# A change to a kernel

A Trainium2 kernel in Tile. Each change is traced through the code before it is run; then its result is given, and at the end why.

## The inputs

From the reference program:

~~~python
D_MODEL = 1024
BATCH = 1
SEQ = 256
DEPTH = 2
DEC_BATCH = 8
DEC_SEQ = 16
PAST_LEN = 256
CHUNK = 64
HEAD_DIM = 64
N_MIXERS = 2
A_HEADS = 16
A_LEFT_CHUNKS = 8
A_REL_CLIP = 128
B_Q_HEADS = 16
B_KV_HEADS = 4
B_WINDOW = 128
B_LEFT_CHUNKS = B_WINDOW // CHUNK
D_FF = 2816
ROPE_THETA = 10000.0
LN_EPS = 1e-5
DEEPNORM_ALPHA = (2.0 * DEPTH) ** 0.25
DEEPNORM_BETA = (8.0 * DEPTH) ** -0.25
N_A_LAYERS = (DEPTH + 1) // 2
N_B_LAYERS = DEPTH // 2
kernel_name = "streaming_chunkband_sinkswa_macaron_step"
_drawn_inputs = setup_inputs
def setup_inputs(seed: int = 0) -> dict:
    key = jax.random.key(seed)
    ks = jax.random.split(key, 16)
    f32 = jnp.float32
    def nrm(k, shape, scale):
        return scale * jax.random.normal(k, shape, f32)
    la = min(A_LEFT_CHUNKS * CHUNK, PAST_LEN)
    lb = min(B_WINDOW, PAST_LEN)
    qkv_b_cols = (B_Q_HEADS + 2 * B_KV_HEADS) * HEAD_DIM
    return {
        "x_prompt": nrm(ks[0], (BATCH, SEQ, D_MODEL), 1.0),
        "x_sample": nrm(ks[1], (DEC_BATCH, DEC_SEQ, D_MODEL), 1.0),
        "cache_a_k": nrm(ks[2], (N_A_LAYERS, DEC_BATCH, la, A_HEADS, HEAD_DIM), 1.0),
        "cache_a_v": nrm(ks[3], (N_A_LAYERS, DEC_BATCH, la, A_HEADS, HEAD_DIM), 1.0),
        "cache_b_k": nrm(ks[4], (N_B_LAYERS, DEC_BATCH, lb, B_KV_HEADS, HEAD_DIM), 1.0),
        "cache_b_v": nrm(ks[5], (N_B_LAYERS, DEC_BATCH, lb, B_KV_HEADS, HEAD_DIM), 1.0),
        "ln_g": 1.0 + nrm(ks[6], (DEPTH, 3, D_MODEL), 0.02),
        "ln_b": nrm(ks[7], (DEPTH, 3, D_MODEL), 0.02),
        "w_ffn_in": nrm(ks[8], (DEPTH, 2, D_MODEL, 2 * D_FF), D_MODEL ** -0.5),
        "w_ffn_down": nrm(ks[9], (DEPTH, 2, D_FF, D_MODEL), DEEPNORM_BETA * D_FF ** -0.5),
        "w_qkv_a": nrm(ks[10], (N_A_LAYERS, D_MODEL, 3 * A_HEADS * HEAD_DIM), D_MODEL ** -0.5),
        "w_o_a": nrm(ks[11], (N_A_LAYERS, A_HEADS * HEAD_DIM, D_MODEL),
                     DEEPNORM_BETA * (A_HEADS * HEAD_DIM) ** -0.5),
        "rel_bias_a": nrm(ks[12], (N_A_LAYERS, A_HEADS, 2 * A_REL_CLIP + 1), 0.5),
        "w_qkv_b": nrm(ks[13], (N_B_LAYERS, D_MODEL, qkv_b_cols), D_MODEL ** -0.5),
        "w_o_b": nrm(ks[14], (N_B_LAYERS, B_Q_HEADS * HEAD_DIM, D_MODEL),
                     DEEPNORM_BETA * (B_Q_HEADS * HEAD_DIM) ** -0.5),
        "sinks_b": nrm(ks[15], (N_B_LAYERS, B_Q_HEADS), 1.0),
    }
def setup_inputs(seed=0):
    import zlib
    import numpy as np
    out = dict(_drawn_inputs(seed))
    spreads = {}
    factors = {'sinks_b': 8.0}
    for name, (base, spread) in spreads.items():
        noise = np.random.default_rng([zlib.crc32(name.encode()), seed]).standard_normal(out[name].shape)
        drawn = base * np.exp(spread * noise) if base else spread * noise
        out[name] = __import__('jax').numpy.asarray(drawn.astype(out[name].dtype))
    for name, factor in factors.items():
        out[name] = (out[name] * factor).astype(out[name].dtype)
    return out
~~~

## The kernel

This version passes the check below. Parts that the changes do not touch are left out, as marked.

~~~python
import math
from contextlib import ExitStack
import numpy as np
import concourse.bass as bass
import concourse.tile as tile
from concourse import mybir
from concourse.masks import make_identity
from concourse._compat import with_exitstack
F32 = mybir.dt.float32
F32R = mybir.dt.float32r
AF = mybir.ActivationFunctionType
ALU = mybir.AluOpType
AX = mybir.AxisListType
PSUM = bass.MemoryType.PSUM
P = 128
D = 1024
KC = D // P
T = 384
NT = T // P
SEQ = 256
DB, DS = 8, 16
PAST = 256
HD = 64
# ... lines 24 to 30 stand in the diff
WINB = 128
ALPHA = 4.0 ** 0.25
EPS = 1e-5
SCALE = HD ** -0.5
NEG = -3.0e38
WARM = 2
@with_exitstack
def encoder_step(ctx, tc, a, o):
    nc = tc.nc
    const = ctx.enter_context(tc.tile_pool(name="const", bufs=1))
    xp = ctx.enter_context(tc.tile_pool(name="xp", bufs=1))
    gp = ctx.enter_context(tc.tile_pool(name="gp", bufs=1))
    stp = ctx.enter_context(tc.tile_pool(name="stp", bufs=4))
    wr = ctx.enter_context(tc.tile_pool(name="wr", bufs=3))
    ps = ctx.enter_context(tc.tile_pool(name="ps", bufs=8, space=PSUM))
    ident = const.tile([P, P], F32, name="ident")
    make_identity(nc, ident)
    mhalf = const.tile([P, 1], F32, name="mhalf")
    nc.gpsimd.memset(mhalf, -0.5)
# ... lines 50 to 70 stand in the diff
                    w = slice(c.start * P, c.stop * P)
                    nc.sync.dma_start(raw[:, w], a["w_first"][k, :, w])
                split(xTf[:, k].rearrange("p (t q) -> p t q", q=P), xh[:, :, k], xl[:, :, k])
# ... lines 74 to 104 stand in the diff
        nc.gpsimd.dma_start(gb[:, 1, :], a["ln_b"][layer, n].partition_broadcast(P))
        return gb
    def to_xT(t):
        for h in range(2):
            pt = bank()
            for j in range(4):
                nc.tensor.transpose(
                    out=pt[:, j * P:(j + 1) * P],
                    in_=x[:, t, (4 * h + j) * P:(4 * h + j + 1) * P],
                    identity=ident,
                )
            split(
                pt.rearrange("p (j q) -> p j q", q=P),
# ... lines 118 to 123 stand in the diff
        for h in range(2):
            sl = slice(h * 512, (h + 1) * 512)
            nc.vector.scalar_tensor_tensor(
                z[:, sl], z[:, sl], alpha, acc[h], op0=ALU.mult, op1=ALU.add
            )
            nc.vector.bn_stats(st[:, h, :], z[:, sl])
        mv = stp.tile([P, 2], F32, name="mv")
        nc.vector.bn_aggr(mv, st.rearrange("p a b -> p (a b)"))
        ve = stp.tile([P, 1], F32, name="ve")
        nc.vector.tensor_scalar(ve, mv[:, 1:2], eps, None, op0=ALU.add)
        rstd = stp.tile([P, 1], F32, name="rstd")
        nc.gpsimd.tensor_tensor(rstd, ve, mhalf, op=ALU.pow)
        for h in range(2):
            sl = slice(h * 512, (h + 1) * 512)
            nc.vector.scalar_tensor_tensor(
                z[:, sl], z[:, sl], mv[:, 0:1], gb[:, 0, sl], op0=ALU.subtract, op1=ALU.mult
            )
            if final and t < NT - 1 and h:
                nc.scalar.mul(z[:, sl], z[:, sl], rstd)
                nc.gpsimd.tensor_tensor(z[:, sl], z[:, sl], gb[:, 1, sl], op=ALU.add)
            else:
                nc.vector.scalar_tensor_tensor(
                    z[:, sl], z[:, sl], rstd, gb[:, 1, sl], op0=ALU.mult, op1=ALU.add
                )
            if final:
# ... lines 149 to 172 stand in the diff
            def gated(hf, gate, up, name):
                sg = tp.tile(list(hf.shape), F32, name=name)
                nc.scalar.activation(sg, gate, AF.Silu)
                nc.vector.tensor_tensor(hf, sg, up, op=ALU.mult)
            def in_chunk(j):
# ... lines 178 to 200 stand in the diff
                    q = slice(t * P, (t + 1) * P)
                    pt = bank()
                    for j in range(2):
                        nc.tensor.transpose(out=pt[:, j * P:(j + 1) * P], in_=hf[:, j, :], identity=ident)
                    with tc.high_priority(offset=30):
                        for j in range(2):
                            split(pt[:, j * P:(j + 1) * P], hs[j][0][:, q], hs[j][1][:, q])
                last = None
                for t in range(NT):
                    flush(t)
                    pk = bank()
                    pv = pk.rearrange("p (s f) -> p s f", s=4)
# ... lines 213 to 223 stand in the diff
                    if last:
                        turn(*last)
                    last = t, hf
                for wn in ws:
                    W.done(wn)
                yield
                turn(*last)
# ... lines 231 to 250 stand in the diff
                    W.done(wn)
                for j in range(2):
                    hf = tp.tile([P, T], F32, name="hf")
                    gated(hf, pks[2 * j], pks[2 * j + 1], "sg")
                    hs[j] = hp.tile([P, T], F32R, name="hh"), hp.tile([P, T], F32R, name="hl")
                    split(hf, hs[j][0], hs[j][1])
            if first:
                opening()
                with tc.issue_after(hold(hs[1])):
# ... lines 260 to 281 stand in the diff
                    if h == 1:
                        flush(t - 1)
                    for j in range(NF - NTAIL, NF):
                        down(j, ws[j], t, h)
                        if t == NT - 1 and h == 1:
# ... lines 287 to 292 stand in the diff
        )
    class Flow:
        def __init__(self, room, width):
            self.room, self.width, self.clock = room, width, 0.0
            self.waiting, self.active, self.done = [], [], set()
        def add(self, needs, takes, unit):
            self.waiting.append((needs, takes, unit))
        def fits(self, takes):
            return all(
                sum(e[2].get(r, 0) for e in self.active) + n <= self.room[r] for r, n in takes.items()
            )
        def step(self, e):
            said = next(e[1], None)
            if said is None:
# ... lines 307 to 312 left out
        def pump(self):
            moved = False
            for e in list(self.active):
                if e[0] <= self.clock and e[4] <= self.done and self.fits(e[3]):
                    self.step(e)
                    moved = True
            for w in list(self.waiting):
                if len(self.active) >= self.width:
                    break
                if w[0] <= self.done and self.fits(w[1]):
                    self.waiting.remove(w)
                    e = [0.0, w[2], {}, {}, set()]
                    self.active.append(e)
                    self.step(e)
# ... lines 327 to 331 left out
        def until(self, *what):
            while not set(what) <= self.done:
                if not self.pump():
                    able = [
                        e for e in self.active
                        if e[4] <= self.done and self.fits({r: n for r, n in e[3].items() if r != "bank"})
# ... lines 338 to 340 left out
                    self.step(e)
    class Mixer:
        def __init__(self, kind, stack):
            self.kind = kind
            self.mp = stack.enter_context(tc.tile_pool(name=f"mp{kind}", bufs=1))
            self.m1 = stack.enter_context(tc.tile_pool(name=f"mo{kind}", bufs=1))
            self.m2 = stack.enter_context(tc.tile_pool(name=f"mq{kind}", bufs=2))
            self.m3 = stack.enter_context(tc.tile_pool(name=f"mr{kind}", bufs=3))
            self.m4 = stack.enter_context(tc.tile_pool(name=f"ms{kind}", bufs=4))
            self.oTp = self.mp.tile([P, KC, SEQ], F32, name=f"oTp{kind}")
            self.whole = set(range(KC))
            self.oTs = self.mp.tile([P, KC, P], F32, name=f"oTs{kind}")
            room = {"bank": 6, "kt": 2, "vc": 3, "s": 4, "bt": 4, "pT": 3, "ob": 2}
            if kind == "b":
                room = {"bank": 6, "sp": 3, "s": 3, "pTp": 2, "pT": 2, "qr": 2}
            self.flow = Flow(room, 6 if kind == "a" else 7)
            self.x_read = False
        def prompt_unit(self, c, qT, kT, v_of, heads, mask_of):
            masks = [mask_of(h) for h in heads]
            yield 0, 2.1, {"bt": 2}, {"bank": 2, "s": 2}
            pks = [bank(), bank()]
            for r in range(2):
                w = slice(64 * r, 64 * r + 64)
                nc.tensor.matmul(pks[r][:, 0:256], qT[w, 128:256], kT[w, 0:256], start=True, stop=True)
            for r in range(2):
                w = slice(64 * r, 64 * r + 64)
                nc.tensor.matmul(pks[r][:, 256:384], qT[w, 0:128], kT[w, 0:128], start=True, stop=True)
            ss = []
            for r in range(2):
                h = heads[r]
                s = self.m4.tile([P, T], F32, name="s")
                nm = stp.tile([P, 2], F32, name="nm")
                scores(s[:, 0:256], pks[r][:, 0:256], masks[r], nm[:, 0:1])
                scores(s[:, 256:384], pks[r][:, 256:384], masks[r][:, 128:256], nm[:, 1:2])
                sm = stp.tile([P, 2], F32, name="sm")
                for i, w in enumerate((slice(0, 256), slice(256, 384))):
# ... lines 377 to 381 left out
                for i, w in enumerate((slice(0, 256), slice(256, 384))):
                    nc.vector.tensor_scalar(s[:, w], s[:, w], rc[:, i:i + 1], None, op0=ALU.mult)
                ss.append(s)
            self.flow.done.add(("sc", c))
            yield 0.65, 2.45, {"bank": 2, "s": 2}, {"bank": 2, "pT": 2}
            pTs = []
            for r in range(2):
                pt = bank()
                for i, j in enumerate((2, 0, 1)):
                    nc.tensor.transpose(
                        out=pt[:, i * P:(i + 1) * P], in_=ss[r][:, j * P:(j + 1) * P], identity=ident
                    )
                pT = self.m3.tile([P, T], F32, name="pT")
                nc.scalar.copy(pT[:, :T], pt[:, :T])
                pTs.append(pT)
            yield 0.65, 0.455, {"bank": 2, "pT": 2}, {"bank": 1}
            po = bank()
            for r in range(2):
                w = slice(64 * r, 64 * r + 64)
                nc.tensor.matmul(po[w, 0:256], v_of(0, heads[r]), pTs[r][:, 0:256], start=True, stop=False)
            for r in range(2):
                w = slice(64 * r, 64 * r + 64)
# ... lines 404 to 407 left out
        def put_prompt(self, c, po):
            self.flow.clock += 0.65
            if self.x_read:
                self.split_prompt(c, po)
            else:
                nc.scalar.copy(self.oTp[:, c], po)
            self.flow.done.add(("p", c))
        def split_prompt(self, c, o):
            self.whole.discard(c)
            split(o.rearrange("p (t q) -> p t q", q=P), xh[:, 0:2, c], xl[:, 0:2, c])
# ... lines 418 to 427 stand in the diff
            for t, ks in [(t, ks) for ks in halves for t in range(2)] + [(2, ks) for ks in halves]:
                if t == 2:
                    self.flow.until(*samples[ks[0] // 4::2])
                    w = slice(ks[0], ks[0] + 4)
                    split(self.oTs[:, w], xh[:, 2, w], xl[:, 2, w])
                if ks[0] == 0:
                    accs[t] = [bank(), bank()]
                for k in ks:
                    if t == 0:
# ... lines 437 to 439 left out
                        ws[k] = W.take()
                    project(k, ws[k], t)
                    if t == 2:
                        W.done(ws[k])
                    self.flow.slot(1.3)
                if ks[0]:
                    with tc.high_priority(offset=5):
                        layer_norm(t, accs[t], ALPHA, EPS, gb, False)
                else:
# ... lines 449 to 462 stand in the diff
                for t in range(NT):
                    if first:
                        flush(t)
                    for i in range(KC // per):
                        if first and 2 * i == KC // per:
                            flush(t + 1)
                        products(i, t)
                        if whole and t == NT - 1:
                            W.done(ws[i])
                    each(t, acc[t])
                if not whole:
                    for wn in ws:
                        W.done(wn)
                return
            for i in range(KC // per):
                ws.append(W.take())
                for t in range(NT):
                    products(i, t)
                W.done(ws[i])
            for t in range(NT):
                each(t, acc[t])
    def mixer_a():
        with ExitStack() as st:
# ... lines 486 to 488 left out
            v = m.mp.tile([P, NT, D], F32, name="va")
# ... lines 490 to 494 left out
            def v_half(g):
                c = slice(512 * g, 512 * g + 512)
                def keep(t, acc):
                    nc.scalar.copy(v[:, t, c], acc)
                    nc.scalar.dma_start(o["av"][t, :, c], v[:, t, c])
                m.natural(512, keep, first=g == 0)
                flow.done.add(("v", g))
            def mask_of(h):
                bt = m.m4.tile([P, SEQ], F32, name="bt")
                nc.sync.dma_start(bt, a["bias_p"][h])
                return bt
            def qk(c):
                if c >= 2:
# ... lines 508 to 520 stand in the diff
                            flow.slot(1.95)
                    W.done(wn)
                    if s == 0:
                        qT = m.m2.tile([P, SEQ], F32, name="qTa")
                        nc.scalar.mul(qT, pk[:, 0:SEQ], SCALE)
                        pv = pk[:, SEQ:T].rearrange("p (b q) -> p b q", q=DS)
                        nc.scalar.mul(qbd[0:64, c, :, 0:DS], pv[0:64], SCALE)
                        nc.scalar.mul(qbd[64:P, c, :, DS:2 * DS], pv[64:P], SCALE)
                    else:
                        kT = m.m2.tile([P, T], F32, name="kTa")
                        nc.scalar.copy(kT, pk[:, :T])
                        nc.scalar.dma_start(o["akT"][c], kT)
                        nc.scalar.copy(kTs[:, c, :], pk[:, SEQ:T])
                        flow.done.add(("qk", c))
                        units[c] = qT, kT
            units = {}
            def prompt(c):
                qT, kT = units[c]
# ... lines 539 to 541 left out
            def sample(b, g):
# ... lines 543 to 552 left out
                pk = bank()
                for j in range(4):
                    nc.tensor.matmul(
                        pk[32 * j:32 * j + 32, 0:n], qbd[:, 4 * g + j, b, :], kt[:, j, :], start=True, stop=True
                    )
                s = m.m4.tile([P, T], F32, name="s")
                nm = stp.tile([P, 1], F32, name="nms")
                scores(s[:, :n], pk[:, :n], bs[:, g, :], nm)
# ... lines 561 to 565 left out
                pt = bank()
                for i in range(2):
                    nc.tensor.transpose(out=pt[:, i * P:(i + 1) * P], in_=s[:, i * P:(i + 1) * P], identity=ident)
                nc.tensor.transpose(out=pt[0:DS, PAST:PAST + P], in_=s[:, PAST:n], identity=ident)
                pT = m.m3.tile([P, T], F32, name="pT")
                nc.scalar.copy(pT[:, :PAST], pt[:, :PAST])
                nc.scalar.copy(pT[0:DS, PAST:PAST + P], pt[0:DS, PAST:PAST + P])
                yield 0.35, 1.78, {"vc": 1, "bank": 1, "pT": 1}, {"bank": 1, "ob": 1}
                po = bank()
                for i in range(3):
                    for j in range(4):
                        w = slice(i * P + 32 * j, i * P + 32 * j + 32)
                        d = slice(j * P, (j + 1) * P)
# ... lines 579 to 589 left out
                pv = pq[:, :P].rearrange("p (j r q) -> p j r q", j=4, r=2)
                w = slice(b * DS, b * DS + DS)
                for r in range(2):
                    e = slice(64 * r, 64 * r + 64)
                    nc.scalar.copy(m.oTs[e, 4 * g:4 * g + 4, w], pv[e, :, r, :])
                flow.done.add(("s", b, g))
            def add_p(c):
                flow.add({("qk", c), ("v", c // 4)}, {"bt": 2}, prompt(c))
            def add_s(b, g):
                flow.add({("qk", max(4 * g - 1, 0))}, {"kt": 1}, sample(b, g))
# ... lines 600 to 629 left out
    def mixer_b(sunk):
        with ExitStack() as st:
# ... lines 632 to 663 left out
            def keys(t, acc):
# ... lines 665 to 667 left out
                pt = bank()
# ... lines 669 to 684 left out
            def queries(t, c, acc):
# ... lines 686 to 690 left out
                pt = bank()[:, 0:HD * nh]
# ... lines 692 to 706 left out
            def prompt(c):
                g = c // 4
                pks = [bank(), bank()]
# ... lines 710 to 738 left out
                for h, js in enumerate(((0, 1, 2, 4), (3, 5))):
                    pt = bank()
                    for i, j in enumerate(js):
                        nc.tensor.transpose(
                            out=pt[:, i * P:(i + 1) * P], in_=sp[:, j * P:(j + 1) * P], identity=ident
                        )
                    nc.scalar.copy(
                        pT[:, 4 * h:4 * h + len(js)].rearrange("p j r q -> p (j r q)"), pt[:, 0:len(js) * P]
# ... lines 747 to 749 left out
                for t, js in enumerate((slice(0, 4), slice(4, 6))):
                    for r in range(2):
                        w = slice(64 * r, 64 * r + 64)
# ... lines 753 to 763 left out
            def sample(b, g):
                pk = bank()[:, 0:2 * n].rearrange("p (i k) -> p i k", i=2)
                for i in range(2):
                    for r in range(2):
                        w = slice(64 * r, 64 * r + 64)
                        nc.tensor.matmul(
                            pk[w, i, :], qs[w, g, b + i].rearrange("p j q -> p (j q)"), kc[w, b + i, g, :],
# ... lines 771 to 773 left out
                nc.vector.tensor_reduce(nm, pk, axis=AX.X, op=ALU.max, negate=True)
# ... lines 775 to 777 left out
                for i in range(2):
                    nc.scalar.activation(
                        s[:, i], pk[:, i], AF.Exp, bias=nm[:, i:i + 1], accum_out=sm[:, i:i + 1]
# ... lines 781 to 783 left out
                nc.vector.tensor_tensor(sm, sm, es, op=ALU.add)
                rc = stp.tile([P, 2], F32, name="rc")
                nc.vector.reciprocal(rc, sm)
                for i in range(2):
                    nc.vector.tensor_scalar(s[:, i], s[:, i], rc[:, i:i + 1], None, op0=ALU.mult)
                yield 0.5, 3.5, {"bank": 1, "s": 1}, {"bank": 1, "pT": 1}
                pt = bank()
                for i in range(2):
                    nc.tensor.transpose(out=pt[:, i * P:(i + 1) * P], in_=s[:, i, 0:P], identity=ident)
                for i in range(2):
                    nc.tensor.transpose(
                        out=pt[0:DS, (2 + i) * P:(3 + i) * P], in_=s[:, i, P:n], identity=ident
                    )
                pT = m.m2.tile([P, 512], F32, name="pT")
                nc.scalar.copy(pT[:, 0:2 * P], pt[:, 0:2 * P])
                nc.vector.tensor_copy(pT[0:DS, 2 * P:], pt[0:DS, 2 * P:])
                yield 0.45, 0.7, {"bank": 1, "pT": 1}, {"bank": 1}
                po = bank()[:, 0:P].rearrange("p (i m) -> p i m", i=2)
                for i in range(2):
                    for l in range(2):
                        for r in range(2):
                            w = slice(64 * r, 64 * r + 64)
                            u = slice((2 * l + i) * P + 64 * r, (2 * l + i) * P + 64 * r + 64)
                            d = slice(P * g + 64 * r, P * g + 64 * r + 64)
# ... lines 808 to 811 left out
                for i in range(2):
                    w = slice((b + i) * DS, (b + i) * DS + DS)
                    nc.scalar.copy(m.oTs[:, 4 * g:4 * g + 4, w], po[:, i, :].rearrange("p (j q) -> p j q", q=DS))
                flow.done.add(("s", b, g))
            def add_p(c):
                flow.add({("k", 0), ("k", 1), ("q", 0, c), ("q", 1, c)}, {"bank": 2, "sp": 1}, prompt(c))
            def add_s(b, g):
                flow.add({("k", 2)} | {("q", 2, 4 * g + j) for j in range(4)}, {"bank": 1, "s": 1}, sample(b, g))
            def take_q(t, acc):
                flow.add(set(), {"qr": 1}, queries(t, 0, acc))
            def take_kv(t, acc):
                flow.add(set(), {"qr": 1}, keys(t, acc[:, 0:KVB * HD]))
                nc.scalar.copy(v[:, t, :], acc[:, KVB * HD:])
                if t >= 1:
                    nc.scalar.dma_start(o["bv"][t - 1], v[:, t, :])
            def take_q2(t, acc):
                flow.waiting.insert(t, (set(), {"qr": 1}, queries(t, 4, acc)))
            m.natural(512, take_q, first=True)
# ... lines 830 to 840 left out
            m.finish(gb, [("s", b, g) for b in range(0, DB, 2) for g in range(2)])
    order = ffn_order(0, 0)
    w = a["w_qk_a"]
    for g in range(2):
        order += [a["w_v_a"][g, i] for i in range(KC // 2)]
        order += [w[s, c] for c in range(4 * g, 4 * g + 4) for s in range(2)]
    order += [a["w_o_a"][k] for k in range(KC)]
    order += ffn_order(0, 1) + ffn_order(1, 0)
    order += [a["w_qkv_b"][c, i] for c in range(3) for i in range(KC // 2)]
# ... lines 850 to 865 stand in the diff
        mixer_a()
    ffn(0, 1, 2)
    ffn(1, 0, 0)
    mixer_b(sunk)
    ffn(1, 1, 2, final=True)
def _layout(i):
    c = np.ascontiguousarray
    f = {k: np.asarray(v) for k, v in i.items()}
    x = np.concatenate([f["x_prompt"].reshape(SEQ, D), f["x_sample"].reshape(DB * DS, D)])
    w_in = f["w_ffn_in"].reshape(2, 2, KC, P, 2, NF, P)
# ... lines 876 to 885 left out
    pair = np.array([8 * g + 4 * r + j for g in range(2) for j in range(4) for r in range(2)])
    wqb = np.concatenate([wqb[:, :D].reshape(D, HB, HD)[:, pair].reshape(D, D), wqb[:, D:]], axis=1)
    wqkv = np.concatenate([wqb[:, :512], wqb[:, D:], wqb[:, 512:D]], axis=1)
    wob = f["w_o_b"][0].reshape(HB, HD, D)[pair]
    half = HD // 2
    pos = np.concatenate([np.arange(SEQ), PAST + np.arange(DB * DS) % DS]).astype(np.float32)
    inv = np.float32(10000.0) ** (-np.arange(half, dtype=np.float32) / np.float32(half))
# ... lines 893 to 895 left out
    return {
        "x": c(x.reshape(NT, P, D)),
        "xT": c(x.T.reshape(KC, P, T).transpose(1, 0, 2)),
        "w_in": c(w_in.transpose(0, 1, 5, 4, 3, 2, 6).reshape(2, 2, NF, 2, P, KC * P)),
        "w_first": c(
            w_in[0, 0, :, :, :, 0:2].transpose(0, 1, 3, 2, 4).reshape(KC, P, 4 * P)
        ),
        "w_down": c(f["w_ffn_down"].reshape(2, 2, NF, P, D)),
# ... lines 904 to 917 left out
        "rope": c(rope.reshape(2, NT, P, HD).transpose(2, 0, 1, 3).astype(np.float32)),
    }
_OUTS = {
    "y": (NT, P, D),
    "akT": (8, P, T),
    "av": (NT, P, D),
# ... lines 924 to 926 left out
def kernel(**inputs):
# ... lines 928 to 930 left out
    data = _layout(inputs)
# ... lines 932 to 940 left out
    y = y.reshape(T, D)
    ak = akT.reshape(D, T).T
    av = av.reshape(T, D)
# ... lines 944 to 955 left out
~~~

## The check

Each version is built for the chip and then run in the instruction-level simulator with its race detector on. The run must end, and the outputs must be finite and agree with the reference within bounds. A version can fail by a data race, a semaphore race, a deadlock, NaN or inf, wrong values, a read of memory that it has not written, or a refusal by the build. The simulator fills memory that was never written with NaN and refuses most reads of bytes that still belong to an earlier tile. Tile gives a tile its slot at its first write; tiles of one tag take their slots in the order in which the code first writes them, while other ready work may be reordered; a deadlock over slots is found when the kernel is built.

## Change 1, to the kernel above

~~~diff
--- before.py
+++ after.py
@@ -24,7 +24,10 @@
 FF = 2816
 NF = FF // P
 NTAIL = 4
-RING = 8
+RING = 16
+UNIT = 512
+PLAIN = 4
+HQ = 64
 HA = 16
 HB, KVB = 16, 4
 CLIP = 128
@@ -50,21 +53,57 @@
     x = xp.tile([P, NT, D], F32, name="x")
     xh = xp.tile([P, NT, KC, P], F32R, name="xh")
     xl = xp.tile([P, NT, KC, P], F32R, name="xl")
-    ring_h = xp.tile([P, RING, 1024], F32R, name="ring_h")
-    ring_l = xp.tile([P, RING, 1024], F32R, name="ring_l")
+    ring_h = xp.tile([P, RING, UNIT], F32R, name="ring_h")
+    ring_l = xp.tile([P, RING, UNIT], F32R, name="ring_l")
     def bank():
         return ps.tile([P, 512], F32, name="bank")
     def split(src, hi, lo):
         nc.scalar.copy(hi, src)
         nc.vector.tensor_tensor(lo, src, hi.bitcast(F32), op=ALU.subtract)
+    class Chunk:
+        names = ("A11", "A12", "S2", "S1", "S3", "A22", "S4")
+        def __init__(self, ffn, gate, up):
+            self.ffn, self.src = ffn, (gate, up)
+        def make(self, name, hi, lo):
+            def add(out, p, q):
+                nc.vector.tensor_tensor(out, p, q, op=ALU.add)
+            if name == "A11":
+                raw = W.pairs.tile([P, 4, UNIT], F32, name="pair")
+                for s in range(2):
+                    nc.sync.dma_start(raw[:, 2 * s:2 * s + 2, :].rearrange("p a f -> p (a f)"), self.src[s])
+                self.a11, self.a12, self.a21, self.a22 = (raw[:, i, :] for i in range(4))
+                self.s1 = W.pairs.tile([P, UNIT], F32, name="s1")
+                split(self.a11, hi, lo)
+                add(self.s1, self.a21, self.a22)
+            elif name == "A12":
+                split(self.a12, hi, lo)
+                self.s3 = self.a21
+                add(self.s3, self.a11, self.a21)
+            elif name == "S2":
+                self.s2 = self.a11
+                add(self.s2, self.s1, self.a11)
+                split(self.s2, hi, lo)
+            elif name == "S1":
+                split(self.s1, hi, lo)
+            elif name == "S3":
+                split(self.s3, hi, lo)
+            elif name == "A22":
+                split(self.a22, hi, lo)
+            else:
+                add(self.a12, self.s2, self.a12)
+                split(self.a12, hi, lo)
     class Weights:
-        def __init__(self, order):
-            self.order, self.ready, self.used, self.free = order, 0, 0, [False] * len(order)
+        def __init__(self, jobs):
+            self.jobs, self.ready, self.used, self.units = jobs, 0, 0, 0
+            self.free, self.at, self.ffn, self.pairs = [], [], None, None
         def first(self):
             assert self.ready == 0
+            ring = [r[:, 0:8, :].rearrange("p (s a) f -> p s a f", a=2) for r in (ring_h, ring_l)]
             for k in range(KC):
-                raw = self.slabs[:, k]
-                f = slice(k * P, (k + 1) * P)
+                if k % 2 == 0:
+                    raws = wr.tile([P, 1024], F32, name="raw")
+                raw = raws[:, k % 2 * UNIT:(k % 2 + 1) * UNIT]
+                f = slice(k % 4 * P, (k % 4 + 1) * P)
                 nc.sync.dma_start(xTf[:, k, :], a["xT"][:, k, :])
                 cuts = (0, 1, 4) if k == 0 else (0, 4)
                 for c in map(slice, cuts[:-1], cuts[1:]):
@@ -74,31 +113,54 @@
                 for c in map(slice, cuts[:-1], cuts[1:]):
                     w = slice(c.start * P, c.stop * P)
                     split(
-                        raw[:, w].rearrange("p (s f) -> p s f", f=P), ring_h[:, c, f], ring_l[:, c, f]
-                    )
-            self.ready = 4
+                        raw[:, w].rearrange("p (s f) -> p s f", f=P), ring[0][:, c, k // 4, f], ring[1][:, c, k // 4, f]
+                    )
+            self.ready, self.units, self.at, self.free = 4, 8, [range(2 * i, 2 * i + 2) for i in range(4)], [False] * 8
         def ahead(self):
-            while self.ready < len(self.order) and (self.ready < RING or self.free[self.ready - RING]):
-                i = self.ready % RING
-                raw = wr.tile([P, 1024], F32, name="raw")
-                nc.sync.dma_start(raw, self.order[self.ready])
-                split(raw, ring_h[:, i, :], ring_l[:, i, :])
+            while self.ready < len(self.jobs):
+                job = self.jobs[self.ready]
+                chunk = isinstance(job, tuple)
+                if chunk and job[0].ffn != self.ffn:
+                    return
+                us = range(self.units, self.units + (job if isinstance(job, int) else 1 if chunk else 2))
+                if any(u >= RING and not self.free[u - RING] for u in us):
+                    return
+                self.at.append(us)
+                self.units = us.stop
+                self.free += [isinstance(job, int)] * len(us)
                 self.ready += 1
+                u = us.start % RING
+                if chunk:
+                    job[0].make(job[1], ring_h[:, u, :], ring_l[:, u, :])
+                elif not isinstance(job, int):
+                    raw = wr.tile([P, 1024], F32, name="raw")
+                    nc.sync.dma_start(raw, job)
+                    if u + 2 <= RING:
+                        split(raw.rearrange("p (a f) -> p a f", a=2), ring_h[:, u:u + 2, :], ring_l[:, u:u + 2, :])
+                    else:
+                        for h in range(2):
+                            split(raw[:, h * UNIT:(h + 1) * UNIT], *self.half(self.ready - 1, h))
         def take(self):
             self.ahead()
+            while isinstance(self.jobs[self.used], int):
+                self.used += 1
             n = self.used
             assert n < self.ready
             self.used += 1
             return n
-        def tile(self, n):
-            return ring_h[:, n % RING, :], ring_l[:, n % RING, :]
+        def half(self, n, h):
+            u = self.at[n][h] % RING
+            return ring_h[:, u, :], ring_l[:, u, :]
+        def slab(self, n, k):
+            return tuple(r[:, k % 4 * P:(k % 4 + 1) * P] for r in self.half(n, k // 4))
         def done(self, n):
-            self.free[n] = True
+            for u in self.at[n]:
+                self.free[u] = True
             self.ahead()
-    def mm3(out, lh, ll, rh, rl, first, last):
-        nc.tensor.matmul(out, lh, rh, start=first, stop=False)
-        nc.tensor.matmul(out, lh, rl, start=False, stop=False)
-        nc.tensor.matmul(out, ll, rh, start=False, stop=last)
+    def mm3(out, lh, ll, rh, rl, first, last, partial=False):
+        nc.tensor.matmul(out, lh, rh, start=first, stop=False, skip_group_check=partial)
+        nc.tensor.matmul(out, lh, rl, start=False, stop=False, skip_group_check=partial)
+        nc.tensor.matmul(out, ll, rh, start=False, stop=last, skip_group_check=partial)
     def load_gb(layer, n):
         gb = gp.tile([P, 2, D], F32, name="gb")
         nc.gpsimd.dma_start(gb[:, 0, :], a["ln_g"][layer, n].partition_broadcast(P))
@@ -118,6 +180,29 @@
                 xh[:, t, 4 * h:4 * h + 4, :],
                 xl[:, t, 4 * h:4 * h + 4, :],
             )
+            if comb:
+                if h == 0:
+                    xf = comb[0][2].tile([P, KC, P], F32, name="xf")
+                nc.scalar.copy(xf[:, 4 * h:4 * h + 4, :].rearrange("p k q -> p (k q)"), pt)
+        if comb:
+            combine(xf[:, 0:4, :], xf[:, 4:8, :], t)
+        else:
+            late.append(t)
+    def combine_late():
+        while late:
+            t = late.pop(0)
+            xf = comb[0][2].tile([P, KC, P], F32, name="xf")
+            nc.gpsimd.tensor_tensor(xf, xh[:, t].bitcast(F32), xl[:, t].bitcast(F32), op=ALU.add)
+            combine(xf[:, 0:4, :], xf[:, 4:8, :], t)
+    def combine(b1, b2, t):
+        ch, cl, _ = comb[0]
+        b11, b12, b21, b22 = b1[:, :, 0:HQ], b1[:, :, HQ:P], b2[:, :, 0:HQ], b2[:, :, HQ:P]
+        nc.vector.tensor_tensor(b11, b11, b12, op=ALU.subtract)
+        nc.vector.tensor_tensor(b12, b22, b12, op=ALU.subtract)
+        nc.vector.scalar_tensor_tensor(b22, b11, -1.0, b22, op0=ALU.mult, op1=ALU.subtract)
+        nc.vector.scalar_tensor_tensor(b21, b22, -1.0, b21, op0=ALU.mult, op1=ALU.subtract)
+        for i, f in enumerate((b11, b22, b12, b21)):
+            split(f, ch[:, i, :, t, :], cl[:, i, :, t, :])
     def layer_norm(t, acc, alpha, eps, gb, final):
         z = x[:, t]
         st = stp.tile([P, 2, 6], F32, name="st")
@@ -149,24 +234,65 @@
                 nc.sync.dma_start(o["y"][t, :, sl], z[:, sl])
         if not final:
             pending.append(t)
-    pending = []
+            if t == 0:
+                late.clear()
+    pending, comb, late = [], [], []
     def flush(t):
         while pending and pending[0] <= t:
             to_xT(pending.pop(0))
+    STEPS = ("A11", "A12", None, "S2", "S1", None, "S3", None, None, "A22", "S4", None)
+    def ffn_plan(layer, which):
+        w_in = a["w_in"][layer, which]
+        downs = iter([(j, t, h) for j in range(NF - NTAIL) for t in range(NT) for h in range(2)])
+        n = (NF - NTAIL) * 2 * NT
+        steps, set_ = [], 0
+        for j in range(2, NF):
+            if j < PLAIN:
+                steps.append((j, None))
+                steps += [next(downs) for _ in range(2 * NT)]
+                set_ += 2 * NT
+                continue
+            chunk = Chunk((layer, which), w_in[j, 0], w_in[j, 1])
+            left = (n - 2 * NT * (PLAIN - 2)) * (j - PLAIN + 1) // (NF - PLAIN) + 2 * NT * (PLAIN - 2) - set_
+            set_ += left
+            for i, name in enumerate(STEPS):
+                if name:
+                    steps.append((j, (chunk, name)))
+                elif left:
+                    steps.append(next(downs))
+                    left -= 1
+            steps += [next(downs) for _ in range(left)]
+        assert next(downs, None) is None
+        return steps
     def ffn_order(layer, which):
         w_in, w_down = a["w_in"][layer, which], a["w_down"][layer, which]
-        order = []
-        for j in range(NF):
-            order += [w_in[j, 0], w_in[j, 1]]
-            if 2 <= j < NF - NTAIL + 2:
-                order.append(w_down[j - 2])
-        return order + [w_down[j] for j in range(NF - NTAIL, NF)]
+        order, seen = [w_in[j, s] for j in range(2) for s in range(2)], -1
+        for step in ffn_plan(layer, which):
+            if len(step) == 3:
+                if step[0] > seen:
+                    seen = step[0]
+                    order.append(w_down[seen])
+            elif step[1]:
+                order.append(step[1])
+            else:
+                order += [w_in[step[0], s] for s in range(2)]
+        order += [w_down[j] for j in range(NF - NTAIL, NF)]
+        n = sum(1 if isinstance(o, tuple) else 2 for o in order)
+        return order + ([-n % RING] if n % RING else [])
     gate = []
     def hold(h):
         seen = stp.tile([P, 1], F32, name="seen")
         return nc.gpsimd.tensor_copy(seen, h[1][:, 0:1].bitcast(F32)).ins
     def ffn(layer, which, n, first=False, final=False):
-        with tc.tile_pool(name="hp", bufs=NTAIL + 2) as hp, tc.tile_pool(name="tp", bufs=2) as tp:
+        with ExitStack() as pools:
+            hp = pools.enter_context(tc.tile_pool(name="hp", bufs=NTAIL + 2))
+            tp = pools.enter_context(tc.tile_pool(name="tp", bufs=2))
+            cp = pools.enter_context(tc.tile_pool(name="cp", bufs=1))
+            W.pairs = pools.enter_context(tc.tile_pool(name="pairs", bufs=2))
+            W.ffn = (layer, which)
+            comb[:] = [[cp.tile([P, 4, KC // 2, NT, HQ], F32R, name=n) for n in ("ch", "cl")] + [cp]]
+            if first:
+                start_up(tp)
             gb = None if first else load_gb(layer, n)
             hs = {}
             accs = [[None, None] for _ in range(NT)]
@@ -178,23 +304,78 @@
                 pp = []
                 for s in range(2):
                     wn = W.take()
-                    hi, lo = W.tile(wn)
-                    hi = hi.rearrange("p (k f) -> p k f", k=KC)
-                    lo = lo.rearrange("p (k f) -> p k f", k=KC)
                     pk = bank()[:, :T]
                     pv = pk.rearrange("p (t q) -> p t q", q=P)
                     for k in range(KC):
-                        mm3(pv, hi[:, k], lo[:, k], xh[:, :, k], xl[:, :, k], k == 0, k == KC - 1)
+                        mm3(pv, *W.slab(wn, k), xh[:, :, k], xl[:, :, k], k == 0, k == KC - 1)
                     pp.append(pk)
                     W.done(wn)
                 hf = tp.tile([P, T], F32, name="hf")
                 gated(hf, pp[0], pp[1], "sg")
                 hs[j] = hp.tile([P, T], F32R, name="hh"), hp.tile([P, T], F32R, name="hl")
                 split(hf, hs[j][0], hs[j][1])
+            def halves(b):
+                return b.rearrange("p (t a q) -> p a t q", a=2, q=HQ)
+            def chunk_step(j, name):
+                if name == "A11":
+                    hv["x"], hv["y"] = bank()[:, 0:T // 2], bank()[:, 0:T // 2]
+                    hv["hf"] = tp.tile([P, T], F32, name="hf")
+                    hv["sg"] = tp.tile([P, 2, T // 2], F32, name="sg")
+                    hv["up"] = tp.tile([P, T // 2], F32, name="up")
+                    hs[j] = hp.tile([P, T], F32R, name="hh"), hp.tile([P, T], F32R, name="hl")
+                X, Y, sg, up = hv["x"], hv["y"], hv["sg"], hv["up"]
+                hf = halves(hv["hf"])
+                out = Y if name in ("A11", "S2", "S3", "A22") else X
+                wn = W.take()
+                hi, lo = W.half(wn, 0)
+                for k in range(KC // 2):
+                    f = slice(k * P, (k + 1) * P)
+                    if name in ("S1", "S2", "S3", "A22"):
+                        i = ("S1", "S2", "S3", "A22").index(name)
+                        rh, rl = (c[:, i, k].rearrange("p t q -> p (t q)") for c in comb[0][:2])
+                        ov = out
+                    else:
+                        kk, q = (k, 0) if name == "A11" else (k + 4, 0) if name == "A12" else (k + 4, HQ)
+                        rh, rl = (c[:, :, kk, q:q + HQ] for c in (xh, xl))
+                        ov = out.rearrange("p (t q) -> p t q", q=HQ)
+                    mm3(
+                        ov, hi[:, f], lo[:, f], rh, rl, k == 0 and name in ("A11", "A12", "S1"),
+                        k == KC // 2 - 1, partial=True,
+                    )
+                W.done(wn)
+                def kept(name):
+                    b = tp.tile([P, T // 2], F32, name=name)
+                    nc.scalar.copy(b, Y)
+                    hv[name] = b
+                def gated_half(i, u):
+                    nc.vector.scalar_tensor_tensor(
+                        hf[:, i], u.rearrange("p (t q) -> p t q", q=HQ), -1.0,
+                        sg[:, i].rearrange("p (t q) -> p t q", q=HQ), op0=ALU.mult, op1=ALU.mult,
+                    )
+                def summed(out, kept):
+                    nc.vector.tensor_tensor(out, X, hv[kept], op=ALU.add)
+                if name == "A11":
+                    kept("p1")
+                elif name == "A12":
+                    summed(sg[:, 0], "p1")
+                    nc.scalar.activation(sg[:, 0], sg[:, 0], AF.Silu)
+                elif name == "S2":
+                    kept("u2")
+                elif name == "S3":
+                    kept("u3")
+                    summed(up, "u3")
+                elif name == "A22":
+                    gated_half(0, Y)
+                elif name == "S4":
+                    summed(sg[:, 1], "u2")
+                    nc.scalar.activation(sg[:, 1], sg[:, 1], AF.Silu)
+                    gated_half(1, up)
+                    split(hv["hf"], hs[j][0], hs[j][1])
+            hv = {}
             def first_chunks():
                 ws = [W.take() for _ in range(4)]
-                r = ws[0] % RING
-                assert r + 4 <= RING
+                r = W.at[ws[0]].start % RING
+                assert r + 8 <= RING
                 for j in range(2):
                     hs[j] = hp.tile([P, T], F32R, name="hh"), hp.tile([P, T], F32R, name="hl")
                 def turn(t, hf):
@@ -213,11 +394,12 @@
                     for k in range(KC):
                         if k == 4:
                             flush(t + 1)
-                        f = slice(k * P, (k + 1) * P)
-                        mm3(
-                            pv, xh[:, t, k], xl[:, t, k], ring_h[:, r:r + 4, f], ring_l[:, r:r + 4, f],
-                            k == 0, k == KC - 1,
+                        f = slice(k % 4 * P, (k % 4 + 1) * P)
+                        rh, rl = (
+                            b[:, r:r + 8, :].rearrange("p (s a) f -> p s a f", a=2)[:, :, k // 4, f]
+                            for b in (ring_h, ring_l)
                         )
+                        mm3(pv, xh[:, t, k], xl[:, t, k], rh, rl, k == 0, k == KC - 1)
                     pv = pk.rearrange("p (c s f) -> p c s f", c=2, s=2)
                     hf = tp.tile([P, 2, P], F32, name="hf2")
                     gated(hf, pv[:, :, 0, :], pv[:, :, 1, :], "sg2")
@@ -231,20 +413,17 @@
                 yield
             def down(j, wn, t, h):
                 hh, hl = hs[j]
-                hi, lo = W.tile(wn)
                 q = slice(t * P, (t + 1) * P)
-                c = slice(h * 512, (h + 1) * 512)
                 if accs[t][h] is None:
                     accs[t][h] = bank()
-                mm3(accs[t][h], hh[:, q], hl[:, q], hi[:, c], lo[:, c], j == 0, j == NF - 1)
+                mm3(accs[t][h], hh[:, q], hl[:, q], *W.half(wn, h), j == 0, j == NF - 1)
             def opening():
                 ws = [W.take() for _ in range(4)]
                 pks = [bank()[:, :T] for _ in ws]
                 for k in range(KC):
-                    f = slice(k * P, (k + 1) * P)
-                    for s, pk in enumerate(pks):
+                    for wn, pk in zip(ws, pks):
                         mm3(
-                            pk.rearrange("p (t q) -> p t q", q=P), ring_h[:, s, f], ring_l[:, s, f],
+                            pk.rearrange("p (t q) -> p t q", q=P), *W.slab(wn, k),
                             xh[:, :, k], xl[:, :, k], k == 0, k == KC - 1,
                         )
                 for wn in ws:
@@ -260,22 +439,36 @@
                     gb = load_gb(layer, n)
             else:
                 fc = first_chunks()
+                combine_late()
                 next(fc)
-            for j in range(2, NF):
-                in_chunk(j)
-                if first and j < 2 + NT:
+            wd = {}
+            for step in ffn_plan(layer, which):
+                if len(step) == 3:
+                    j, t, h = step
+                    if j not in wd:
+                        wd[j] = W.take()
+                    down(j, wd[j], t, h)
+                    if t == NT - 1 and h == 1:
+                        W.done(wd[j])
+                    continue
+                j, job = step
+                if job:
+                    chunk_step(j, job[1])
+                    if job[1] != "S4":
+                        continue
+                else:
+                    in_chunk(j)
+                if first and j == 2:
+                    for t in range(NT):
+                        combine(*(xTf[:, i:i + 4, t * P:(t + 1) * P] for i in (0, 4)), t)
+                if first and PLAIN <= j < PLAIN + NT:
                     with tc.issue_after(hold(hs[j])):
-                        nc.gpsimd.dma_start(x[:, j - 2, :], a["x"][j - 2])
+                        nc.gpsimd.dma_start(x[:, j - PLAIN, :], a["x"][j - PLAIN])
                 if first and j == 8:
                     gate.append(hold(hs[j]))
                 if j == 2 and not first:
                     next(fc)
-                if j < NF - NTAIL + 2:
-                    wn = W.take()
-                    for t in range(NT):
-                        for h in range(2):
-                            down(j - 2, wn, t, h)
-                    W.done(wn)
+            comb.clear()
             ws = {j: W.take() for j in range(NF - NTAIL, NF)}
             for t in range(NT):
                 for h in range(2):
@@ -287,6 +480,7 @@
                             W.done(ws[j])
                 with tc.high_priority(offset=20):
                     layer_norm(t, accs[t], 2.0 * ALPHA, 4.0 * EPS, gb, final)
+            W.ffn = None
     def scores(out, products, bias, least):
         nc.vector.tensor_tensor_reduce(
             out, products, bias, scale=-1.0, scalar=-NEG, op0=ALU.add, op1=ALU.min, accum_out=least
@@ -418,10 +612,8 @@
         def finish(self, gb, samples):
             accs = {}
             def project(k, wn, t):
-                hi, lo = W.tile(wn)
                 for h in range(2):
-                    c = slice(h * 512, (h + 1) * 512)
-                    mm3(accs[t][h], xh[:, t, k], xl[:, t, k], hi[:, c], lo[:, c], k == 0, k == KC - 1)
+                    mm3(accs[t][h], xh[:, t, k], xl[:, t, k], *W.half(wn, h), k == 0, k == KC - 1)
             ws = [None] * KC
             self.x_read = True
             halves = (range(0, KC // 2), range(KC // 2, KC))
@@ -449,14 +641,14 @@
                     flush(t - 2)
         def natural(self, n, each, first=False, whole=False):
             per = 1024 // n
+            assert per == 2
             ws, acc = [], [None] * NT
             def products(i, t):
                 if i == 0:
                     acc[t] = bank()[:, 0:n]
-                hi, lo = W.tile(ws[i])
                 for j in range(per):
-                    k, c = per * i + j, slice(j * n, (j + 1) * n)
-                    mm3(acc[t], xh[:, t, k], xl[:, t, k], hi[:, c], lo[:, c], k == 0, k == KC - 1)
+                    k = per * i + j
+                    mm3(acc[t], xh[:, t, k], xl[:, t, k], *W.half(ws[i], j), k == 0, k == KC - 1)
                 self.flow.slot(1.3)
             if first or whole:
                 ws = [W.take() for _ in range(KC // per)]
@@ -508,13 +700,10 @@
                     flow.until(("sc", c - 2))
                 for s in range(2):
                     wn = W.take()
-                    hi, lo = W.tile(wn)
-                    hi = hi.rearrange("p (k f) -> p k f", k=KC)
-                    lo = lo.rearrange("p (k f) -> p k f", k=KC)
                     pk = bank()
                     for k in range(KC):
                         mm3(
-                            pk[:, :T].rearrange("p (t q) -> p t q", q=P), hi[:, k], lo[:, k], xh[:, :, k], xl[:, :, k],
+                            pk[:, :T].rearrange("p (t q) -> p t q", q=P), *W.slab(wn, k), xh[:, :, k], xl[:, :, k],
                             k == 0, k == KC - 1,
                         )
                         if k % 4 == 3:
@@ -850,16 +1039,14 @@
     order += [a["w_o_b"][k] for k in range(KC)]
     order += ffn_order(1, 1)
     W = Weights(order)
-    with tc.tile_pool(name="ini", bufs=1) as ini:
-        xTf = ini.tile([P, KC, T], F32, name="xTf")
-        W.slabs = ini.tile([P, KC, 4 * P], F32, name="slabs")
-        warm = ini.tile([P, 512], F32, name="warm")
+    xTf = x.rearrange("p t d -> p (t d)").rearrange("p (k n) -> p k n", k=KC)
+    def start_up(pool):
+        warm = pool.tile([P, 512], F32, name="warm")
         nc.vector.memset(warm, 0.0)
         idle = bank()
         for _ in range(WARM):
             nc.tensor.matmul(idle, warm[:, 0:P], warm, start=True, stop=True)
         W.first()
-        W.ahead()
     ffn(0, 0, 0, first=True)
     with tc.issue_after(gate[0]):
         sunk = load_sinks()
~~~

### Trace

1. Hunks in order.
 - Constants: `RING = 16` units of `UNIT = 512`, `PLAIN = 4`, `HQ = 64`.
 - `ring_h`/`ring_l` become [P,16,512], the same bytes as before.
 - New `Chunk` makes seven weight operands from a `pair` tile and an `s1` tile.
 - `Weights` counts units; its jobs are slabs, chunk tuples or padding ints. `first` stages through `wr`.
 - `mm3` gains `skip_group_check`.
 - `to_xT`, `combine_late` and `combine` fill `ch`/`cl` through `xf`.
 - `ffn_plan`/`ffn_order` interleave chunk steps with downs. `chunk_step` uses banks X, Y and tags p1, u2, u3, up, sg, hf.
 - `down`, `opening`, `finish`, `natural` and `qk` index by `half`/`slab`; `first_chunks` by a view of the ring.
 - `xTf` aliases `x`; `start_up` runs inside the first ffn.

2. Algebra, right side. B11 is k 0-3, q 0-63; B12 is q 64-127; B21 and B22 are k 4-7. `combine` makes b11 = B11-B12 = -T1, b12 = B22-B12 = T3, b22 = -b11-B22 = T1-B22 = -T2, b21 = -b22-B21 = T2-B21 = T4. The stored order (b11,b22,b12,b21) is -T1,-T2,T3,T4, indexed by ("S1","S2","S3","A22").

3. Left side. Do the plus signs in `add` break the scheme? Take A21' = -up and A22' = -up. Then s1 = -S1', s2 = s1+a11 = -S2', s3 = a11+a21 = S3', and s4 = a12+s2 = S4'. The signs pair: s1·(-T1) = P5, s2·(-T2) = P6, s3·T3 = P7, a22·T4 = -P4. The minus is undone in `gated_half` with -1.0.

4. Accumulation. A11 starts Y = P1, kept as p1. A12 starts X = P2; sg0 = X+p1 = C11. S2: Y = P1+P6, kept as u2. S1 restarts X = P5. S3: Y = u3; up = X+u3 = C22'. A22: Y = C21', gated at once. S4: X = P5+P3; sg1 = X+u2 = C12. S4 reads `k + 4, HQ`, which is B22. All correct.

5. PSUM bits. A non-start matmul follows a stop and a read. The Trainium skill's PSUM page says bits stay set until the next `first_mm`, and that a synchronised partial read is allowed. X and Y are separate banks, so one start cannot clear the other. Each vector op has one PSUM input.

6. In-place makes. `split(self.a11...)` precedes s1. s3 overwrites a21 only after s1 read it. s2 overwrites a11 after s3 read it. s4 uses s2 (in a11) and a12 after a12's split. Each order is code order, which the tile dependencies keep.

7. Ring. ffn units: 8 + 8 (j = 2,3) + 36 (downs) + 126 (18 chunks × 7) + 8 = 186; the padding is 6, so 192. mixer_a takes 32 slabs = 64 units; mixer_b takes 20 = 40. Starts for the ffns: 0, 256, 448, 680, mod 16 = 0, 0, 0, 8. `assert r + 8 <= RING` holds, with 16 at the last. A slab at unit 15 takes the `else` branch, and `half` wraps each unit.

8. Can `assert n < self.ready` fail while a down slab is held? Row 2 is taken after A12 of chunk 4. Chunk 4 has 96//18 = 5 downs, and the sixth comes after A12 of chunk 5. Between lie S2,S1,S3,A22,S4,A11,A12: 7 units. A held slab blocks only units 16 later. Tail: 4 slabs, 8 units. `at` and `free` also grow for ints, and `take` skips them, so the indices agree.

9. Plan against `hs`. The plain steps issue 12 downs, rows 0 and 1; each chunk then adds 5 or 6. Chunk 12: 12+42+4 = 58 downs before S4, so rows 0-8 are finished, while the six `hh` slots need only row 6. Chunk 21: 106 downs, row 15 finished. hs[2] exists before row 2. Total 108, so the closing assert holds.

10. Banks: six accs plus X and Y make 8. The next chunk's Y is first written after the previous Y's last read in `gated_half(0, Y)`, earlier in code. The second `next(fc)` runs within step (2, None), before any acc bank is written. No cycle over slots.

11. `late`. The ffn tail clears `comb` first, so flushed t values enter `late`, and `layer_norm` at t = 0 clears stale ones. In the next ffn `combine_late` takes those, and `flush` in `first_chunks` takes the rest through `xf`; every t is combined before chunk 4. `xf` has one slot: t+1 waits on combine(t), which does not need t+1. `combine_late` on GpSimd touches only SBUF.

12. Alias. xTf holds 8×384 = 3×1024 elements, exactly `x`. Its last readers are the combines at j = 2; the `x` DMAs come at j = 4..6 in code, as overlaps of the same tile, and cover all of x before `layer_norm`. `w_first` slots are (j,s); the ring view puts k at half k//4, offset k%4, the same as `slab`.

13. Space in an ffn, bytes per partition. xp: 3×12288 + 2×32768 = 102400. gp 8192, wr 12288, hp 12×1536 = 18432. tp: hf and sg 6144, p1/u2/u3/up 6144, and warm 4096 or hf2/sg2 4096: 16384. cp: 24576+4096 = 28672. pairs: 16384+4096 = 20480. Sum 206848. const is 516 or slightly more; the small stp tiles are about 1.5 to 2 KB with padding. About 209300 against about 208 KiB. It fits with some 3.5 KB spare; the tile holding the sinks is in left-out lines, but 16 sinks are small.

14. Pair prefetch. `job[0].ffn != self.ffn` stops chunk loads outside their ffn, so `W.pairs` is always the open pool. Pair j+2 needs pair j free, and its S4 make is earlier in the job order.

15. Remaining shapes. `halves(hf)[:, i]` is [P,3,64] and matches X/Y viewed as (t q). Both halves are written before the split. ch[:, i, k] flattens to 192 contiguous. In `natural`, k = 2i+j is half j. `down` and `finish` use half h for columns 512h.

16. Weighing: no fault found. The riskiest new access is the accumulation into X/Y after interim reads, closed by `k == 0 and name in ("A11", "A12", "S1")` on separate banks. The tightest resource is SBUF, in the ffn about 3.5 KB below the limit. The forecast is a pass, with a small remaining risk of a refusal over space.

Verdict before the run: it passes the check (chance of passing: 83 in 100).

### Result

The version passed the check. It also gave the right result on a Trainium2 chip.

## Why change 1 passed

A near version read memory that it had not written, or went out of bounds:

~~~text
RuntimeError: Attempt to read data for sbuf tensor ch_5556 (id: 579) accessed memory that's potentially conflicting with
  - qbda_3422 (line 675, id: 278)
~~~

From that version to this one:

~~~diff
--- before.py
+++ after.py
@@ -187,5 +187,12 @@
         if comb:
             combine(xf[:, 0:4, :], xf[:, 4:8, :], t)
-    comb = []
+        else:
+            late.append(t)
+    def combine_late():
+        while late:
+            t = late.pop(0)
+            xf = comb[0][2].tile([P, KC, P], F32, name="xf")
+            nc.gpsimd.tensor_tensor(xf, xh[:, t].bitcast(F32), xl[:, t].bitcast(F32), op=ALU.add)
+            combine(xf[:, 0:4, :], xf[:, 4:8, :], t)
     def combine(b1, b2, t):
         ch, cl, _ = comb[0]
@@ -228,5 +235,7 @@
         if not final:
             pending.append(t)
-    pending = []
+            if t == 0:
+                late.clear()
+    pending, comb, late = [], [], []
     def flush(t):
         while pending and pending[0] <= t:
@@ -431,4 +440,5 @@
             else:
                 fc = first_chunks()
+                combine_late()
                 next(fc)
             wd = {}
@@ -459,4 +469,5 @@
                 if j == 2 and not first:
                     next(fc)
+            comb.clear()
             ws = {j: W.take() for j in range(NF - NTAIL, NF)}
             for t in range(NT):
@@ -470,5 +481,4 @@
                 with tc.high_priority(offset=20):
                     layer_norm(t, accs[t], 2.0 * ALPHA, 4.0 * EPS, gb, final)
-            comb.clear()
             W.ffn = None
     def scores(out, products, bias, least):
~~~

Each feed-forward block opens a new `cp` pool and new `ch`/`cl`, and `chunk_step` reads all three t of them. A t reaches the new tiles only if `combine` runs for it after `comb[:]` is set. `to_xT`, however, may run earlier, during a mixer or the previous block's tail, because `finish` and that tail call `flush` too.

The near version combined only `if comb:`. During `mixer_a`, `comb` is empty, so the t flushed by `flush(t - 2)` in `finish` had `xh`/`xl` written but no `combine`. The next block then read that part of `ch_5556`. Its bytes had last belonged to `qbda_3422`, a tile of `mixer_a`, which is what the message reports. That t = 0 was the missing part is likely; the message names no index.

Here `late.append(t)` records such a t. `combine_late()`, run after the new tiles exist and before `next(fc)`, rebuilds x from `xh` + `xl` and combines it. The t still pending go through `flush` in `first_chunks`. Moving `comb.clear()` ahead of the tail also sends the tail's flushes to `late` instead of to the dying `ch`, which matters between `ffn(0, 1, 2)` and `ffn(1, 0, 0)`. `late.clear()` at t = 0 drops entries of an older x.

The rule, from the check and the message: for most reads, the matmul reads of `ch`/`cl` here among them, a fresh pool tile must be written over every part read.

The trace in hindsight. The forecast was right. Step 11 decided it: it followed the flushed t values into `late`, then through `combine_late` and `flush`, and found "every t is combined before chunk 4". The closing step named the X/Y accumulation as the riskiest access instead; the near run points to `ch` coverage. Recounted: 8 + 8 + 36 + 126 + 8 = 186 units, padding 6; ring starts 0, 256, 448, 680; 58 and 106 downs; 206848 bytes. The result settles the space doubt of step 13, which rested partly on left-out lines, and the accumulation onto X and Y after interim reads, on the chip as well.

To carry over. When derived operands move into a tile of a pool reopened per block, list for each index which call writes it after the new tile exists, including indices whose producer already ran in an earlier block or mixer.
